# A change to a kernel

A Trainium2 kernel in raw Bass. Each change is traced through the code before it is run; then its result is given, and at the end why.

## The inputs

From the reference program:

~~~python
D_MODEL = 1024
BATCH = 1
SEQ = 1024
DEPTH = 2
N_HEADS = 8
HEAD_DIM = 64
ATT_WIDTH = N_HEADS * HEAD_DIM
POOL_GROUPS = 4
POOL_WIDTH = D_MODEL - ATT_WIDTH
POOL_GROUP_DIM = POOL_WIDTH // POOL_GROUPS
POOL_WINDOWS = (2, 4, 8, 16)
MIX_WIDTH = ATT_WIDTH + POOL_WIDTH
IN_WIDTH = 3 * ATT_WIDTH + POOL_WIDTH
DILATED_BRANCHES = ((128, 1), (512, 4), (2048, 16))
ROT_DIM = HEAD_DIM // 4
ROPE_THETA = 500000.0
N_EXPERT_GROUPS = 4
EXPERTS_PER_GROUP = 4
N_EXPERTS = N_EXPERT_GROUPS * EXPERTS_PER_GROUP
TOP_K_IN_GROUP = 2
D_EXPERT = D_MODEL // 4
RMS_EPS = 1e-6
NEG_INF = -1e30
kernel_name = "hybrid_dilated_attn_pool_hiermoe"
_drawn_inputs = setup_inputs
def setup_inputs(seed: int = 0) -> dict:
    key = jax.random.key(seed)
    ks = jax.random.split(key, 16)
    f32 = jnp.float32
    nrm = lambda k, shape: jax.random.normal(k, shape, dtype=f32)
    return {
        "x": nrm(ks[0], (BATCH, SEQ, D_MODEL)),
        "norm1_gain": 1.0 + 0.02 * nrm(ks[1], (DEPTH, D_MODEL)),
        "w_in": nrm(ks[2], (DEPTH, D_MODEL, IN_WIDTH)) * D_MODEL ** -0.5,
        "q_norm_gain": 1.0 + 0.02 * nrm(ks[3], (DEPTH, HEAD_DIM)),
        "k_norm_gain": 1.0 + 0.02 * nrm(ks[4], (DEPTH, HEAD_DIM)),
        "w_pool": nrm(ks[5], (DEPTH, POOL_GROUPS, POOL_GROUP_DIM, POOL_GROUP_DIM)) * POOL_GROUP_DIM ** -0.5,
        "pool_scale": 1.0 + 0.02 * nrm(ks[6], (DEPTH, POOL_WIDTH)),
        "w_out": nrm(ks[7], (DEPTH, MIX_WIDTH, D_MODEL)) * MIX_WIDTH ** -0.5,
        "norm2_gain": 1.0 + 0.02 * nrm(ks[8], (DEPTH, D_MODEL)),
        "w_group": nrm(ks[9], (DEPTH, D_MODEL, N_EXPERT_GROUPS)) * D_MODEL ** -0.5,
        "b_group": 0.01 * nrm(ks[10], (DEPTH, N_EXPERT_GROUPS)),
        "w_router": nrm(ks[11], (DEPTH, D_MODEL, N_EXPERTS)) * D_MODEL ** -0.5,
        "b_router": 0.01 * nrm(ks[12], (DEPTH, N_EXPERTS)),
        "w_gate": nrm(ks[13], (DEPTH, N_EXPERTS, D_MODEL, D_EXPERT)) * D_MODEL ** -0.5,
        "w_up": nrm(ks[14], (DEPTH, N_EXPERTS, D_MODEL, D_EXPERT)) * D_MODEL ** -0.5,
        "w_down": nrm(ks[15], (DEPTH, N_EXPERTS, D_EXPERT, D_MODEL)) * D_EXPERT ** -0.5,
    }
def setup_inputs(seed=0):
    import zlib
    import numpy as np
    out = dict(_drawn_inputs(seed))
    spreads = {}
    factors = {'q_norm_gain': 6.743, 'k_norm_gain': 8.0, 'b_group': 2.873, 'b_router': 4.261}
    for name, (base, spread) in spreads.items():
        noise = np.random.default_rng([zlib.crc32(name.encode()), seed]).standard_normal(out[name].shape)
        drawn = base * np.exp(spread * noise) if base else spread * noise
        out[name] = __import__('jax').numpy.asarray(drawn.astype(out[name].dtype))
    for name, factor in factors.items():
        out[name] = (out[name] * factor).astype(out[name].dtype)
    return out
~~~

## The kernel

This version passes the check below. Parts that the changes do not touch are left out, as marked.

~~~python
import math
from contextlib import ExitStack
import numpy as np
import concourse.bass as bass
from concourse import mybir
P = 128
DEPTH, SEQ, D = 2, 1024, 1024
HEADS, HD = 8, 64
ATT = HEADS * HD
NG, GD = 4, 128
POOL_WINDOWS = (2, 4, 8, 16)
BRANCHES = ((128, 1), (512, 4), (2048, 16))
ROT, THETA = HD // 4, 500000.0
EG, EPG = 4, 4
NE, FE = EG * EPG, 256
EPS = 1e-6
NEG = -1e30
T = SEQ // P
K = D // P
PAIRS = HEADS // 2
BLOCKS = (2 * SEQ - NE) // P + NE
ROWS = BLOCKS * P
NR = EG + NE
C_MASK, C_ID, C_LOW, C_ONE = 0, SEQ, SEQ + P, SEQ + 2 * P
# ... lines 25 to 59 left out
    both = np.concatenate([cos, cos], 1), np.concatenate([-sin, sin], 1)
# ... lines 61 to 73 left out
def trunk(nc, x, norm1_gain, w_in, q_norm_gain, k_norm_gain, w_pool, pool_scale, w_out,
# ... lines 75 to 80 left out
    with ctx:
        def sb(name, shape, dt=f32):
            return ctx.enter_context(nc.sbuf_tensor(name, shape, dt))
        def sem(name):
            return ctx.enter_context(nc.semaphore(name))
# ... lines 86 to 88 left out
        xr = sb("x_res", [P, T, D])
# ... lines 90 to 104 left out
        AT_A = (arena_start - big_start) // 4
# ... lines 106 to 117 left out
        ps = ctx.enter_context(nc.psum_tensor("ps", [P, 8, 512], f32))
# ... lines 119 to 142 left out
        AT_E, E_GU, E_ALL = AT_V // 2, K * 2 * FE, K * 2 * FE + 2 * D
        assert AT_E + SLOTS * E_ALL <= AT_Q + 4 * SEQ
        w_gu = [big[:, AT_E + i * E_ALL:AT_E + i * E_ALL + E_GU].rearrange("p (k n) -> p k n", k=K)
# ... lines 146 to 173 left out
        xg = [xr[:, 2 + i, :] for i in range(RING)]
        xgT_hi = nc.alloc_sbuf_tensor_at("xgT_hi", [P, D], f32r, offset=xr_start)[:, :].rearrange("p (k n) -> p k n", n=P)
        xgT_lo = nc.alloc_sbuf_tensor_at("xgT_lo", [P, D], f32r, offset=xr_start + 4 * D)[:, :].rearrange("p (k n) -> p k n", n=P)
        HALF_GU = K * 2 * FE // 2
        gu_hi = [part(f"gu_hi{i}", at, HALF_GU) for i, at in enumerate((0, 2 * HALF_GU, AT_A))]
        gu_lo = [part(f"gu_lo{i}", at + HALF_GU, HALF_GU) for i, at in enumerate((0, 2 * HALF_GU, AT_A))]
# ... lines 180 to 185 left out
        y = [xr[:, 2 + RING + i, :] for i in range(RING)]
        ident = cst[:, C_ID:C_ID + P]
# ... lines 188 to 190 left out
        x_ready = sem("x_ready")
# ... lines 192 to 194 left out
        xt_done = sem("xt_done")
# ... lines 196 to 227 left out
        poolT_ready = sem("poolT_ready")
        pool_top = sem("pool_top")
        pool_split = sem("pool_split")
        wo_split = sem("wo_split")
        cat_top = sem("cat_top")
        cat_ready = sem("cat_ready")
        op_done = sem("op_done")
        op_half = sem("op_half")
        x_half = sem("x_half")
        xt2_half = sem("xt2_half")
        h2T_half = sem("h2T_half")
        xtm_half = sem("xtm_half")
        xg_half = sem("xg_half")
        x_upd = sem("x_upd")
        sd2 = sem("sd2")
        xs2_ready = sem("xs2_ready")
        xt2_done = sem("xt2_done")
        h2T_ready = sem("h2T_ready")
        rt_done = sem("rt_done")
        logits = sem("logits")
        ge_ready = sem("ge_ready")
        ge_exp = sem("ge_exp")
        dm_ready = sem("dm_ready")
        dm_exp = sem("dm_exp")
        chosen = sem("chosen")
        ranked = sem("ranked")
        placed = sem("placed")
        counted = sem("counted")
        located = sem("located")
# ... lines 257 to 262 stand in the diff
        may_add = sem("may_add")
        may_clear = sem("may_clear")
        gu_loaded = sem("gu_loaded")
# ... lines 266 to 269 left out
        gu_top = sem("gu_top")
        gu_split = sem("gu_split")
# ... lines 272 to 283 left out
        def upto(l, per_layer, n):
            return l * per_layer + n + BIAS
        def upto_added(l, n):
            return l * (16 * BLOCKS) + 16 * n
        s_id = sem("s_id")
# ... lines 289 to 296 left out
        s_dn = [sem(f"s_dn{i}") for i in range(SLOTS)]
        s_xg = [sem(f"s_xg{i}") for i in range(RING)]
        s_base, s_add = sem("s_base"), sem("s_add")
# ... lines 300 to 305 stand in the diff
        class Chain:
            def __init__(self, eng, s):
                self.eng, self.s, self.n = eng, s, 0
# ... lines 309 to 362 left out
        def first(t):
            return isinstance(t, int) and t == 0
# ... lines 365 to 383 left out
        def R(name, inner=None):
            return places[name].rearrange("p (a b) -> p a b", b=inner) if inner else places[name]
        ROW_PARAMS = ((norm1_gain, G1, K), (norm2_gain, G2, K), (pool_scale, PSC, NG))
        block = ctx.enter_context(nc.Block())
# ... lines 388 to 394 stand in the diff
            def load_in(l, i, c):
                win = w_in[ds(l, 1), :, :].rearrange("a (k p) n -> p (a k) n", p=P)
                for g in range(2):
                    k = slice(g * K // 2, (g + 1) * K // 2)
                    sp.dma_start(raw_in[i][:, k, :], win[:, k, c * 512:(c + 1) * 512]).then_inc(s_win[i][g], 16)
            sp.sem_inc(gu_loaded, BIAS)
# ... lines 401 to 403 left out
            sp.dma_start(cst[:, C_ID + P:C_ALL], consts[:, C_ID + P:C_ALL]).then_inc(s_cst, 16)
# ... lines 405 to 409 left out
            with sp.Fori(0, DEPTH) as l:
                wout = w_out[ds(l, 1), :, :].rearrange("a (k p) n -> p (a k) n", p=P)
                with sp.If(l > 0):
# ... lines 413 to 424 stand in the diff
                    for t in range(2, 2 + RING):
                        sp.dma_start(xr[:, t, :], out[t * P:(t + 1) * P, :]).then_inc(s_again[t], 16)
                    for t in range(2, 2 + RING):
                        sp.wait_ge(s_again[t], l * 16)
                        sp.sem_inc(x_ready, 1)
                    sp.wait_ge(s_add, upto_added(l, 0))
                    sp.sem_inc(s_passed, 1)
                    for t in range(2 + RING, T):
                        sp.dma_start(xr[:, t, :], out[t * P:(t + 1) * P, :]).then_inc(s_again[t], 16)
                    for t in range(2 + RING, T):
                        sp.wait_ge(s_again[t], l * 16)
                        sp.sem_inc(x_ready, 1)
# ... lines 437 to 443 left out
                sp.wait_ge(x_ready, upto(l, T, T))
# ... lines 445 to 453 left out
                def load_gu(e):
                    slot = slot_of(e)
                    for w, c in ((w_gate, 0), (w_up, FE)):
                        sp.dma_start(w_gu[slot][:, :, c:c + FE],
# ... lines 458 to 464 left out
                def report_gu(e):
                    sp.wait_ge(s_gu[slot_of(e)], l * (32 * (NE // SLOTS)) + 32 * (e // SLOTS + 1))
                    sp.sem_inc(gu_loaded, 1)
# ... lines 468 to 472 left out
                sp.wait_ge(cat_ready, upto(l, T, T))
# ... lines 474 to 489 left out
                sp.wait_ge(routed, upto(l, 1, 1))
                sp.sem_inc(s_passed, 1)
                for e in range(SLOTS, NE + 2):
                    if e < NE:
                        ended = sp.value_load(start_i[0:1, e - SLOTS + 1:e - SLOTS + 2], min_val=0, max_val=BLOCKS)
                        sp.wait_ge(gu_split, upto(l, 2 * BLOCKS, 2 * ended))
# ... lines 496 to 508 left out
                with sp.If(l < DEPTH - 1):
                    for i, c in ((0, 0), (1, 2)):
                        ended = sp.value_load(start_i[0:1, NE - 3 + i:NE - 2 + i], min_val=0, max_val=BLOCKS)
                        sp.wait_ge(gu_split, upto(l, 2 * BLOCKS, 2 * ended))
                        sp.sem_inc(s_passed, 1)
# ... lines 514 to 519 stand in the diff
            pool.wait_ge(s_ms, 2)
            for s in (x_ready, pooled, wo_split):
                pool.sem_inc(s, BIAS)
            pool.wait_ge(s_x[0], 16)
            pool.sem_inc(x_ready, 1)
            pool.wait_ge(s_win[0][1], 16)
            pool.dma_start(xr[:, 1, :], x[0, P:2 * P, :]).then_inc(s_x[1], 16)
            pool.wait_ge(s_win[1][1], 16)
            for t in range(2, T):
                pool.dma_start(xr[:, t, :], x[0, t * P:(t + 1) * P, :]).then_inc(s_x[t], 16)
            for t in range(1, T):
                pool.wait_ge(s_x[t], 16)
                pool.sem_inc(x_ready, 1)
            pool.dma_start(cst[:, C_MASK:C_ID], consts[:, C_MASK:C_ID]).then_inc(s_mask, 16)
# ... lines 534 to 539 left out
            with pool.Fori(0, DEPTH) as l:
# ... lines 541 to 549 left out
                def pool_group(g):
# ... lines 551 to 564 left out
                    ins = nc.gpsimd.tensor_tensor(out=u[:, PAD:], in0=src[:, PAD:], in1=u[:, PAD:],
                                                  op=ALU.subtract)
# ... lines 567 to 571 left out
                def split_out(h, lo, hi):
                    raw = w_o[h].rearrange("p k n -> p (k n)")
                    for at in range(lo, hi, 512):
                        c = slice(at, at + 512)
                        ch.link(nc.gpsimd.tensor_copy(w_o_hi[h][:, c], raw[:, c]))
                        ins = nc.gpsimd.tensor_tensor(out=w_o_lo[h][:, c], in0=raw[:, c],
                                                      in1=w_o_hi[h][:, c].bitcast(f32), op=ALU.subtract)
# ... lines 579 to 592 left out
                pool.wait_ge(rows_known, upto(l, 1, 1))
                pool.sem_inc(s_passed, 1)
                def load_rows(j, slot, m):
                    if not first(j):
# ... lines 597 to 626 left out
        def _(a_):
            sc = nc.scalar
# ... lines 629 to 639 left out
            def square_x(l, t, par_):
                a_.wait_ge(x_ready, upto(l, T, t + 1))
# ... lines 642 to 646 left out
            def in_high(l, i, halves=range(2)):
                raw = raw_in[i].rearrange("p k n -> p (k n)")
                for g in halves:
                    c = slice(g * HALF_IN, (g + 1) * HALF_IN)
                    a_.wait_ge(s_win[i][g], l * 16 + 16)
                    sc.activation(w_in_hi[i % 2][:, c], raw[:, c], ACT.Copy).then_inc(win_top, 1)
            def first_gain(l):
                sc.activation(par[:, G1:G1 + K], par_flat[:, ds(l * NPAR + G1, K)], ACT.Copy).then_inc(gain_in, 1)
            square_x(0, 0, 0)
            a_.wait_ge(rows_t, 1)
            for src, at, n in ROW_PARAMS:
                sc.activation(par_all[:, :, at:at + n], ps[:, 7, DEPTH * at:DEPTH * (at + n)]
                              .rearrange("p (l n) -> p l n", l=DEPTH), ACT.Copy).then_inc(rows_in, 1)
# ... lines 660 to 664 left out
            with a_.Fori(0, DEPTH) as l:
                ch.restart()
                a_.wait_ge(x_ready, upto(l, T, 1))
                sc.activation(par[:, K:NPAR], par_flat[:, ds(l * NPAR + K, NPAR - K)], ACT.Copy).then_inc(params, 1)
                def evac_turned(h, t, n):
# ... lines 670 to 673 left out
                    sc.activation(dst, ps[:, bank, :].rearrange("p (a c) -> p a c", c=P), ACT.Copy).then_inc(t_evac, 1)
                def heads(a):
                    return slice(HD * a, HD * (a + 1)), slice(HD * (1 - a), HD * (2 - a))
                def q_top(p, a):
                    own, other = heads(a)
                    sc.activation(q_parts[a][own, :], qT[own, p, :], ACT.Copy).then_inc(q_high_in, 1)
                def k_top(p, a, c=slice(0, SEQ)):
                    own, other = heads(a)
                    sc.activation(k_high[a][own, c], kT[own, p, c], ACT.Copy).then_inc(k_high_in, 1)
                def k_other(p, a):
                    own, other = heads(a)
                    sc.activation(k_high[a][other, :], kT[own, p, :], ACT.Copy).then_inc(k_copied, 1)
                def in_act(t, par_, h):
# ... lines 687 to 695 left out
                    sc.activation(sqz, ps[:, 2 + 2 * par_, :].rearrange("p (h c) -> p h c", c=HD), ACT.Square,
# ... lines 697 to 701 left out
                    sc.activation(st[:, 32:40], st[:, 16:24], ACT.Sqrt).then_inc(sdz, 1)
                    if not first(t):
# ... lines 704 to 706 left out
                    if h and last(t, T):
                        a_.wait_ge(t_evac, upto(l, 3 * T, 3 * T - 2))
                        k_top(0, 0, slice(P, SEQ))
                    a_.wait_ge(z_done, upto(l, 4 * T, 2 * n + 2))
                    src = ps[:, 3 + 2 * par_, :]
                    if h == 0:
                        sc.activation(v[:, t, :], src, ACT.Copy, scale=r).then_inc(v_copied, 1)
                    else:
                        sc.activation(u_nat, src.rearrange("p (g c) -> p g c", g=NG), ACT.Copy,
# ... lines 716 to 725 left out
                k_top(0, 0, slice(0, P))
                evac_turned(1, T - 1, 2)
                def exp(m):
# ... lines 729 to 731 left out
                    sc.activation(pr[m % 3][:, 0:nk], pr[m % 3][:, 0:nk], ACT.Exp, scale=-1.0,
                                  bias=st[:, 64 + m % 16:65 + m % 16],
                                  accum_out=st[:, 80 + m % 16:81 + m % 16]).then_inc(p_ready, 1)
                def att_evac(p, halves=range(2)):
                    for h in halves:
                        a_.wait_ge(at_done, upto(l, 2 * PAIRS, p * 2 + h + 1))
                        sc.activation(attT[:, p, h * 512:(h + 1) * 512], ps[:, 4 + h, :], ACT.Copy).then_inc(at_ev, 1)
                exp(0)
                for m in range(ROWS_A):
# ... lines 741 to 747 left out
                    sc.activation(prT[b][:, 0:nb, :], ps[:, 4, 0:nb * P]
                                  .rearrange("p (a c) -> p a c", c=P), ACT.Copy).then_inc(pt0_ev, 1)
# ... lines 750 to 766 left out
                    elif n == 10:
                        a_.wait_ge(poolT_ready, upto(l, 2 * NG, 2 * NG))
                        sc.activation(pool_hi, poolT[:, :, 0:P], ACT.Copy).then_inc(pool_top, 1)
                ch.restart()
                def store_tokens(t, par_):
                    a_.wait_ge(xs2_ready, upto(l, T, t + 1))
                    a_.dma_start(token_rows[ds(t * P, P), :], xs2[par_]).then_inc(s_tok[par_], 16)
                    a_.dma_start(out[ds(t * P, P), :], xr[:, t, :]).then_inc(s_base_last if last(t, T) else s_base, 16)
                def cat_high(t, par_):
                    if not first(t):
                        a_.wait_ge(op_done, upto(l, T, t - 1))
                    ins = sc.activation(cat_hi[par_][:, 0:4, :], attT[:, :, ds(t * P, P)], ACT.Copy)
                    if not first(t):
                        ins = sc.activation(cat_hi[par_][:, 4:8, :], poolT[:, :, ds(t * P, P)], ACT.Copy)
                    ins.then_inc(cat_top, 1)
                a_.wait_ge(pv_done, upto(l, 16 * PAIRS, 16 * PAIRS))
                att_evac(PAIRS - 1, [0])
                a_.wait_ge(at_ev, upto(l, 2 * PAIRS, 2 * PAIRS - 1))
# ... lines 785 to 793 stand in the diff
                    ch.link(sc.activation(junk2, xr[:, t, :], ACT.Square, accum_out=st[:, par_:par_ + 1]))
                    sc.activation(st[:, 2 + par_:3 + par_], st[:, par_:par_ + 1], ACT.Sqrt,
                                      bias=eps, scale=1.0 / D).then_inc(sd2, 1)
# ... lines 797 to 804 stand in the diff
                    for h, (turned, done) in enumerate(((xtm_half, xg_half), (xtm_done, xg_top))):
                        a_.wait_ge(turned, upto(l, BLOCKS if h else 1, 1))
                        sc.activation(xgT_hi[:, 4 * h:4 * h + 4, :], ps[:, h, :].rearrange("p (k n) -> p k n", n=P),
                                      ACT.Copy).then_inc(done, 1)
                def rows_high(t):
                    a_.wait_ge(xtm_done, upto(l, BLOCKS, t + 1))
                    sc.activation(xgT_hi, ps[:, 0:2, :].rearrange("p a (k n) -> p (a k) n", n=P), ACT.Copy)\
                        .then_inc(xg_top, 1)
                def moe_down(t, slot, m):
                    a_.wait_ge(dn_done, upto(l, BLOCKS, t + 1))
                    if not first(t):
                        a_.wait_ge(s_add, upto_added(l, t))
                        a_.sem_inc(s_passed, 1)
                    sc.activation(y[slot][:, 512:1024], ps[:, 5, :], ACT.Copy).then_inc(y1_ready, 1)
                    a_.sem_inc(may_add, 1)
                def moe_act(t, slot, m):
                    if not last(t, BLOCKS):
                        raw = raw_gu(expert_of(t + 1), 1)
# ... lines 823 to 825 left out
                    if not last(t, BLOCKS):
                        a_.wait_ge(gu_half, upto(l, BLOCKS, t + 1))
                        gu_high(raw, t + 1, (slot + 1) % RING, 1)
                    a_.wait_ge(gu_done, upto(l, BLOCKS, t + 1))
                    sc.activation(sg, ps[:, 2, 0:FE], ACT.Silu).then_inc(silu_done, 1)
# ... lines 831 to 833 left out
                    if not first(t):
                        moe_down(t - 1, *before(slot, m))
                    a_.wait_ge(a_t_done, upto(l, BLOCKS, t + 1))
                    sc.activation(aT, ps[:, 3, 0:FE].rearrange("p (k c) -> p k c", c=P), ACT.Copy).then_inc(aT_ready, 1)
                    if not near_end(t, BLOCKS):
                        a_.wait_ge(gu_loaded, upto(l, NE, e2 + 1))
                        gu_high(raw2, t + 2, (slot + 2) % RING, 0)
                def maybe_down(t, slot, m):
                    with a_.If(used > t):
                        a_.wait_ge(silu_done, upto(l, BLOCKS, t + 1))
                        a_.wait_ge(aT_ready, upto(l, BLOCKS, t + 1))
                        if not last(t, BLOCKS):
                            a_.wait_ge(gu_split, upto(l, 2 * BLOCKS, 2 * t + (4 if near_end(t, BLOCKS) else 5)))
# ... lines 847 to 855 left out
                def maybe_act(t, slot, m):
                    with a_.If(used > t):
                        moe_act(t, slot, m)
                    with a_.Else():
                        maybe_down(t - 1, *before(slot, m))
                        a_.sem_inc(silu_done, 1)
                        a_.sem_inc(aT_ready, 1)
# ... lines 863 to 871 stand in the diff
                sc.activation(R("e2"), R("dm"), ACT.Exp).then_inc(dm_exp, 1)
                a_.wait_ge(routed, upto(l, 1, 1))
                a_.sem_inc(s_passed, 1)
# ... lines 875 to 884 left out
                raw = raw_gu(e1, 0)
                a_.wait_ge(gu_loaded, upto(l, NE, e1 + 1))
                gu_high(raw, 1, 1, 0)
                def skip_act(t, m, n):
# ... lines 889 to 891 left out
                    a_.sem_inc(gu_top, halves_ahead(t, n))
# ... lines 893 to 896 left out
                with a_.If(l < DEPTH - 1):
                    ch.restart()
                    sc.activation(st[:, 158:159], eps, ACT.Sqrt)
# ... lines 900 to 906 left out
                    square_x(l + 1, 0, 0)
        @block.vector
        def _(dve):
# ... lines 910 to 916 stand in the diff
            def rsqrt(ss, sd, r, tmp, scale):
                ch.link(ve.tensor_scalar(tmp, ss, scale, EPS, ALU.mult, ALU.add))
                ch.link(ve.reciprocal(r, sd))
# ... lines 920 to 927 left out
            def gain1_high(l, n):
                dve.wait_ge(xt_done, upto(l, TURNS, turns_to(n)))
# ... lines 930 to 935 left out
            def gain1_low(l, n):
                hi, lo = hT_hi[tile_of(n) % 2], hT_lo[tile_of(n) % 2]
                dve.wait_ge(hT_top, upto(l, TURNS, turns_to(n)))
                for k in range(K):
                    ins = ve.scalar_tensor_tensor(out=lo[:, k, :], in0=ps[:, k // 4, (k % 4) * P:(k % 4 + 1) * P],
                                                  scalar=par[:, G1 + k:G1 + k + 1], in1=hi[:, k, :].bitcast(f32),
                                                  op0=ALU.mult, op1=ALU.subtract)
# ... lines 943 to 946 left out
            def in_low(l, i, halves=range(2)):
                raw = raw_in[i].rearrange("p k n -> p (k n)")
                for g in halves:
                    c = slice(g * HALF_IN, (g + 1) * HALF_IN)
                    dve.wait_ge(win_top, upto(l, 8, 2 * i + g + 1))
                    ve.tensor_tensor(out=w_in_lo[i % 2][:, c], in0=raw[:, c],
                                     in1=w_in_hi[i % 2][:, c].bitcast(f32), op=ALU.subtract).then_inc(win_split, 1)
            def first_q_low(l):
                dve.wait_ge(q_high_in, upto(l, 2 * PAIRS, 1))
                ve.tensor_tensor(out=q_parts[0][HD:P, :], in0=qT[0:HD, 0, :],
                                 in1=q_parts[0][0:HD, :].bitcast(f32), op=ALU.subtract)
# ... lines 958 to 972 left out
            def norm_qk(l, t, par_, h):
# ... lines 974 to 988 left out
                if not first(t):
# ... lines 990 to 1017 left out
            with dve.Fori(0, DEPTH) as l:
# ... lines 1019 to 1071 left out
                def mixed(n):
                    g, h = n // 2, n % 2
                    dve.wait_ge(pm_done, upto(l, 2 * NG, n + 1))
                    ve.tensor_scalar(poolT[:, g, 512 * h:512 * h + 512], ps[:, 2 * h + 1, :],
                                     par[:, PSC + g:PSC + g + 1], None, ALU.mult).then_inc(poolT_ready, 1)
# ... lines 1077 to 1079 left out
                for m in range(ROWS_A):
# ... lines 1081 to 1089 left out
                    if m == ROWS_A - 4:
                        dve.wait_ge(pool_top, upto(l, 1, 1))
                        ve.tensor_tensor(out=pool_lo, in0=poolT[:, :, 0:P], in1=pool_hi.bitcast(f32),
                                         op=ALU.subtract).then_inc(pool_split, 1)
# ... lines 1094 to 1101 left out
                def add_bias(t, par_):
# ... lines 1103 to 1105 left out
                    ve.scalar_tensor_tensor(out=R("lg", NR)[:, ds(t, 1), :],
# ... lines 1107 to 1109 left out
                                            op1=ALU.add).then_inc(logits, 1)
                def last_half(h):
                    c = slice(512 * h, 512 * (h + 1))
                    return ve.tensor_tensor(out=xr[:, T - 1, c], in0=ps[:, 2 + h, :], in1=xr[:, T - 1, c], op=ALU.add)
                def last_gain(h):
                    c = slice(4 * h, 4 * h + 4)
                    return ve.tensor_tensor(out=h2T[1][:, c, :], in0=ps[:, 4 + h, :].rearrange("p (a c) -> p a c", c=P),
                                            in1=spread(par[:, G2 + 4 * h:G2 + 4 * h + 4], P), op=ALU.mult)
                def gain2(t, par_):
                    dve.wait_ge(xt2_done, upto(l, T, t + 1))
                    ve.tensor_copy(h2T[par_], ps[:, 4:6, :].rearrange("p a (k n) -> p (a k) n", n=P)).then_inc(h2T_ready, 1)
                def cat_low(t, par_):
                    dve.wait_ge(cat_top, upto(l, T, t + 1))
                    for c, src in ((0, attT), (4, poolT))[0:1 if first(t) else 2]:
                        ins = ve.tensor_tensor(out=cat_lo[par_][:, c:c + 4, :], in0=src[:, :, ds(t * P, P)],
                                               in1=cat_hi[par_][:, c:c + 4, :].bitcast(f32), op=ALU.subtract)
                    ins.then_inc(cat_ready, 1)
# ... lines 1127 to 1134 left out
                def choose(t):
                    dve.wait_ge(logits, upto(l, T, t + 1))
# ... lines 1137 to 1148 left out
                    ve.scalar_tensor_tensor(out=R("M", NE)[:, t, :].rearrange("p (g e) -> p g e", e=EPG), in0=places,
                                            scalar=2.0, in1=group, op0=ALU.is_lt, op1=ALU.mult).then_inc(chosen, 1)
# ... lines 1151 to 1154 left out
                    dve.wait_ge(chosen, upto(l, T, t + 1))
# ... lines 1156 to 1161 left out
                def place(a, b):
# ... lines 1163 to 1167 left out
                    dve.sem_inc(placed, n)
# ... lines 1169 to 1175 left out
                                                    op0=ALU.mult, op1=ALU.add))
                    for k in range(2):
                        ins = ve.tensor_tensor(out=in_row[k][:, a:b, :], in0=spread(row[:, :, k], P),
# ... lines 1179 to 1184 stand in the diff
                    if not first(t):
                        gain2(t - 1, 1 - par_)
# ... lines 1187 to 1192 stand in the diff
                        last_gain(0).then_inc(h2T_half, 1)
                        dve.wait_ge(op_done, upto(l, T, t + 1))
                        last_half(1).then_inc(x_upd, 1)
                        dve.wait_ge(xt2_done, upto(l, T, t + 1))
                        last_gain(1).then_inc(h2T_ready, 1)
                    else:
                        dve.wait_ge(op_done, upto(l, T, t + 1))
                        ve.tensor_tensor(out=xr[:, t, :], in0=ps[:, 2 * par_:2 * par_ + 2, :].rearrange("p a c -> p (a c)"),
                                         in1=xr[:, t, :], op=ALU.add).then_inc(x_upd, 1)
# ... lines 1202 to 1208 left out
                    ve.scalar_tensor_tensor(out=xs2[par_], in0=xr[:, t, :], scalar=r, in1=gain2_row,
                                            op0=ALU.mult, op1=ALU.mult).then_inc(xs2_ready, 1)
                    if not (first(t) or last(t, T)):
# ... lines 1212 to 1217 left out
                dve.wait_ge(xs2_ready, upto(l, T, T))
# ... lines 1219 to 1233 left out
                ve.tensor_tensor(out=in_block, in0=R("tmp2", 32), in1=spread(cst[:, C_TOK:C_TOK + 2 * T], 32),
                                 op=ALU.mult).then_inc(located, 1)
                gl, el = lg[:, :, 0:EG], lg[:, :, EG:NR]
                ch.link(ve.tensor_reduce(R("gm"), gl, AX.X, ALU.max))
                ch.link(ve.tensor_tensor(out=R("ge", EG), in0=gl, in1=spread(R("gm"), EG), op=ALU.subtract))
                dve.sem_inc(ge_ready, 1)
                dve.wait_ge(listed, upto(l, 1, 1))
                ve.tensor_scalar(row_tok[:, :], ps[:, 2, 0:32], -1.0, float(SEQ), ALU.mult, ALU.add).then_inc(rows_known, 1)
# ... lines 1242 to 1248 left out
                ve.tensor_scalar(block_e[:, :], R("bef"), -1.0, None, ALU.add).then_inc(routed, 1)
                dve.wait_ge(routed, upto(l, 1, 1))
                dve.wait_ge(rows_known, upto(l, 1, 1))
# ... lines 1252 to 1255 left out
                tt(R("dm"), R("m12", 2)[:, :, 1], R("m12", 2)[:, :, 0], ALU.subtract)
                dve.sem_inc(dm_ready, 1)
                ch.link(ve.tensor_scalar(R("spare"), ps[:, 2, 0:32], 0.0, None, ALU.is_equal))
# ... lines 1259 to 1277 stand in the diff
                dve.wait_ge(dm_exp, upto(l, 1, 1))
                ch.link(ve.tensor_scalar(R("rd"), R("e2"), 1.0, None, ALU.add))
# ... lines 1280 to 1304 left out
                gu_low(raw_gu(e1, 0), 1, 1, 0)
# ... lines 1306 to 1311 left out
                def moe_dve(t, slot, m):
                    if first(t):
                        raw, raw2 = raw_gu(e1, 1), raw_gu(e2, 0)
                    elif not last(t, BLOCKS):
                        raw = raw_gu(expert_of(t + 1), 1)
                        if not near_end(t, BLOCKS):
                            raw2 = raw_gu(expert_of(t + 2), 0)
                    if not (first(t) or last(t, BLOCKS)):
                        gu_low(raw, t + 1, (slot + 1) % RING, 1)
# ... lines 1321 to 1325 left out
                    if first(t):
                        gu_low(raw, t + 1, (slot + 1) % RING, 1)
                    if not first(t):
                        y_evac(t - 1, *before(slot, m))
                    if not near_end(t, BLOCKS):
                        gu_low(raw2, t + 2, (slot + 2) % RING, 0)
# ... lines 1332 to 1341 left out
                def maybe_dve(t, slot, m):
                    with dve.If(used > t):
                        moe_dve(t, slot, m)
                    with dve.Else():
                        maybe_evac(t - 1, *before(slot, m))
                        if not last(t, BLOCKS):
                            dve.sem_inc(xgT_ready, 1)
                            dve.sem_inc(gu_split, 1 if near_end(t, BLOCKS) else 2)
                        dve.sem_inc(a_ready, 1)
                def skip_dve(t, m, n):
                    maybe_evac(t - 1, 0, m)
                    dve.sem_inc(xgT_ready, rows_ahead(t, n))
                    dve.sem_inc(gu_split, halves_ahead(t, n))
# ... lines 1355 to 1372 left out
        def _(pe):
            te = nc.tensor
            for s in (xt_done, z_done, tqk_done, s_done, pt0_done, pt1_done, pv_done, at_done, pm_done,
                      op_done, op_half, xt2_half, xtm_half, xt2_done, rt_done, ranked, counted, listed, gates_listed, xtm_done, gu_done, gu_half, a_t_done, dn_done):
                pe.sem_inc(s, BIAS)
            pe.wait_ge(s_id, 16)
            def transposes(bank, srcs):
                for i, src in enumerate(srcs):
                    ins = te.transpose(ps[:, bank + i // 4, (i % 4) * P:(i % 4 + 1) * P], src, ident)
                return ins
            def idle_turns(bank, n):
                for i in range(n):
                    te.transpose(ps[:, bank, (i % 4) * P:(i % 4 + 1) * P], ident, ident)
            def cols(ap, n):
                return [ap[:, i * P:(i + 1) * P] for i in range(n)]
            def xt(l, n):
                if n < T:
                    pe.wait_ge(x_ready, upto(l, T, n + 1))
                transposes(0, cols(xr[:, tile_of(n), :], K)).then_inc(xt_done, 1)
            xt(0, 0)
            pe.wait_ge(s_rows, 3 * 16)
            te.transpose(ps[:, 7, 0:DEPTH * GQK], par_rows, ident[0:DEPTH * GQK, 0:DEPTH * GQK]).then_inc(rows_t, 1)
            with pe.Fori(0, DEPTH) as l:
# ... lines 1396 to 1417 left out
                def turn(h, t, par_):
# ... lines 1419 to 1421 left out
                    transposes(6, cols(zr, 4)).then_inc(tqk_done, 1)
# ... lines 1423 to 1507 left out
                for m in range(ROWS_A):
                    if m + 2 < ROWS_A:
                        if 3 <= (m + 2) // T < 7 and (m + 2) % T in (4, 5):
                            pe.wait_ge(poolT_ready, upto(l, 2 * NG, 2 * ((m + 2) // T - 3) + m % T - 1))
# ... lines 1512 to 1536 left out
                pe.wait_ge(pool_split, upto(l, 1, 1))
# ... lines 1538 to 1541 left out
                def rank(t):
                    pe.wait_ge(chosen, upto(l, T, t + 1))
# ... lines 1544 to 1548 left out
                def xt2(t, par_):
                    pe.wait_ge(xs2_ready, upto(l, T, t + 1))
                    if not first(t):
                        pe.wait_ge(h2T_ready, upto(l, T, t))
                    transposes(4, cols(xs2[par_], K)).then_inc(xt2_done, 1)
                def router(t, par_, ks=range(K)):
                    if ks[-1] == K - 1:
                        pe.wait_ge(h2T_ready, upto(l, T, t + 1))
# ... lines 1557 to 1562 left out
                def out_pe(t, par_, m):
                    if first(t):
                        pe.wait_ge(s_wr, DEPTH * 2 * 16)
                    else:
                        pe.wait_ge(x_upd, upto(l, T, t - 1))
                    pe.wait_ge(cat_top, upto(l, T, t + 1))
                    att_ks = range(K // 2) if first(t) else range(K)
                    project(t, par_, 0, (0, 1), att_ks, opens=not first(t))
                    pe.wait_ge(cat_ready, upto(l, T, t + 1))
                    ins = project(t, par_, 0, (2,), att_ks, closes=True)
                    if last(t, T):
                        ins.then_inc(op_half, 1)
                    if first(t):
# ... lines 1576 to 1580 left out
                    if last(t, T):
                        project(t, par_, 1, (0,), range(K), opens=True)
                        pe.wait_ge(logits, upto(l, T, t - 1))
                        pe.wait_ge(placed, upto(l, T, t - 3))
# ... lines 1585 to 1587 left out
                        pe.wait_ge(x_half, upto(l, 1, 1))
                        transposes(4, cols(xr[:, T - 1, 0:512], 4)).then_inc(xt2_half, 1)
                        project(t, par_, 1, (2,), range(K), closes=True).then_inc(op_done, 1)
                    else:
                        project(t, par_, 1, (0, 1, 2), range(K), opens=True, closes=True).then_inc(op_done, 1)
                        if not first(t):
                            pe.wait_ge(logits, upto(l, T, t - 1))
                            if t >= 4:
                                pe.wait_ge(placed, upto(l, T, t - 3))
# ... lines 1597 to 1601 left out
                pe.wait_ge(placed, upto(l, T, T - 3))
                pe.wait_ge(h2T_half, upto(l, 1, 1))
                router(T - 1, 1, range(K // 2))
                pe.wait_ge(x_upd, upto(l, T, T))
                transposes(5, cols(xr[:, T - 1, 512:1024], 4)).then_inc(xt2_done, 1)
                rank(T - 2)
                router(T - 1, 1, range(K // 2, K))
                pe.wait_ge(chosen, upto(l, T, T))
# ... lines 1610 to 1612 left out
                pe.wait_ge(located, upto(l, 1, 1))
# ... lines 1614 to 1617 left out
                def xtm(t, slot, m):
                    pe.wait_ge(s_xg[slot], l * (16 * USES[slot]) + 16 * (m + 1))
                    if first(t):
                        pe.wait_ge(routed, upto(l, 1, 1))
                    else:
                        pe.wait_ge(xgT_ready, upto(l, BLOCKS, t))
                    rows = cols(xg[slot], K)
                    if first(t):
# ... lines 1626 to 1628 left out
                        transposes(0, rows).then_inc(xtm_done, 1)
                def weights(t):
                    e = pe.value_load(block_e[0:1, ds(t, 1)], min_val=0, max_val=NE - 1)
# ... lines 1632 to 1637 stand in the diff
                        pe.wait_ge(gu_split, upto(l, 2 * BLOCKS, 2 * t + h + 1))
                        i = (2 * slot + h) % 3
                        for n, (a, b) in enumerate(((xgT_hi, gu_hi[i]), (xgT_hi, gu_lo[i]), (xgT_lo, gu_hi[i]))):
# ... lines 1641 to 1649 left out
                def down(t):
                    pe.wait_ge(aT_ready, upto(l, BLOCKS, t + 1))
                    if not first(t):
# ... lines 1653 to 1670 left out
                def moe_pe(t, slot, m):
                    if first(t):
# ... lines 1673 to 1678 left out
                    if first(t):
# ... lines 1680 to 1682 left out
                    if not first(t):
                        down(t - 1)
                    pe.wait_ge(a_ready, upto(l, BLOCKS, t + 1))
                    transposes(3, cols(act, 2)).then_inc(a_t_done, 1)
# ... lines 1687 to 1713 left out
                    pe.sem_inc(dn_done, n - 1)
                block_steps(pe, used, moe_pe, maybe_pe, skip_pe)
                maybe_down(BLOCKS - 1)
# ... lines 1717 to 1726 stand in the diff
    import concourse.bacc as bacc
    from concourse.bass_utils import run_bass_kernel_spmd
    nc = bacc.Bacc("TRN2", target_bir_lowering=False, num_devices=1)
    arrays = {n: np.ascontiguousarray(inputs[n]) for n in _INS}
    arrays["consts"] = shape_constants()
# ... lines 1732 to 1737 left out
~~~

## The check

Each version is built for the chip and then run in the instruction-level simulator with its race detector on. The run must end, and the outputs must be finite and agree with the reference within bounds. A version can fail by a data race, a semaphore race, a deadlock, NaN or inf, wrong values, a read of memory that it has not written, or a refusal by the build. The simulator fills memory that was never written with NaN and refuses most reads of bytes that still belong to an earlier tile. The race detector takes semaphore waits and drains, with what follows from them, as order. Queue order serves between TensorE's matmuls and transposes, except in the row-tile case below; on another engine it does not order a compute instruction's write after an earlier compute instruction's read, whatever the distance. It also counts as data races, when nothing orders them, two engines on one PSUM bank and 32-partition quadrant, reads included; two matmuls from different row tiles of one tiling mode into one bank and quadrant; and two Pool instructions in which different Q7 cores both read or both write the same 16 partitions, the cores being counted from each operand's start partition. A wait on an engine's compute instruction covers its earlier compute instructions. Most reads of SBUF or PSUM bytes last written under another tensor's name are refused, padding included.

## Change 1, to the kernel above

~~~diff
--- before.py
+++ after.py
@@ -257,6 +257,7 @@
         listed = sem("listed")
         rows_known = sem("rows_known")
         routed = sem("routed")
+        places_known = sem("places_known")
         gate_parts = sem("gate_parts")
         gates_listed = sem("gates_listed")
         spare_may = sem("spare_may")
@@ -300,6 +301,8 @@
         s_base_last = sem("s_base_last")
         s_gain2 = sem("s_gain2")
         s_again = [sem(f"s_again{t}") for t in range(T)]
+        s_first = [sem(f"s_first{h}") for h in range(2)]
+        first_half = sem("first_half")
         s_ms = sem("s_ms")
         s_dve, s_act, s_pool = sem("s_dve"), sem("s_act"), sem("s_pool")
         USES = [(BLOCKS + RING - 1 - i) // RING for i in range(RING)]
@@ -388,7 +391,6 @@
         @block.sync
         def _(sp):
             sp.dma_start(xr[:, 0, :], x[0, 0:P, :]).then_inc(s_x[0], 16)
-            sp.dma_start(ident, consts[:, C_ID:C_ID + P]).then_inc(s_id, 16)
             for src, at, n in ROW_PARAMS:
                 sp.dma_start(par_rows[DEPTH * at:DEPTH * (at + n), :], src.rearrange("l (k p) -> (l k) p", p=P))\
                     .then_inc(s_rows, 16)
@@ -413,12 +415,17 @@
                     used = sp.value_load(start_i[0:1, NE:NE + 1], min_val=2 * SEQ // P, max_val=BLOCKS)
                     sp.wait_ge(s_add, upto_added(0, used))
                     sp.sem_inc(s_passed, 1)
-                    for t in range(2):
-                        sp.dma_start(xr[:, t, :], out[t * P:(t + 1) * P, :]).then_inc(s_again[t], 16)
+                    for h in range(2):
+                        c = slice(512 * h, 512 * (h + 1))
+                        sp.dma_start(xr[:, 0, c], out[0:P, c]).then_inc(s_first[h], 16)
+                    sp.dma_start(xr[:, 1, :], out[P:2 * P, :]).then_inc(s_again[1], 16)
                     sp.sem_inc(spare_may, 1)
-                    for t in range(2):
-                        sp.wait_ge(s_again[t], l * 16)
-                        sp.sem_inc(x_ready, 1)
+                    sp.wait_ge(s_first[0], l * 16)
+                    sp.sem_inc(first_half, 1)
+                    sp.wait_ge(s_first[1], l * 16)
+                    sp.sem_inc(x_ready, 1)
+                    sp.wait_ge(s_again[1], l * 16)
+                    sp.sem_inc(x_ready, 1)
                     for i in range(RING):
                         sp.wait_ge(s_xg[i], l * (16 * USES[i]))
                         sp.sem_inc(s_passed, 1)
@@ -514,6 +521,7 @@
                         load_in((l + 1) % DEPTH, i, c)
         @block.gpsimd
         def _(pool):
+            pool.dma_start(ident, consts[:, C_ID:C_ID + P]).then_inc(s_id, 16)
             ch = Chain(pool, s_pool)
             nc.gpsimd.memset(st[:, 159:160], EPS).then_inc(s_ms, 1)
             nc.gpsimd.memset(start_i[:, :], BLOCKS).then_inc(s_ms, 1)
@@ -785,9 +793,17 @@
                 cat_high(0, 0)
                 att_evac(PAIRS - 1, [1])
                 a_.wait_ge(at_ev, upto(l, 2 * PAIRS, 2 * PAIRS))
+                def gu_high(raw, t, slot, h):
+                    sc.activation(gu_hi[(2 * slot + h) % 3], raw, ACT.Copy).then_inc(gu_top, 1)
+                def first_expert(h):
+                    return w_gu[2][:, h * K // 2:(h + 1) * K // 2, :].rearrange("p k n -> p (k n)")
                 def out_act(t, par_, m):
                     if not last(t, T):
                         cat_high(t + 1, 1 - par_)
+                    else:
+                        a_.wait_ge(gu_loaded, upto(l, NE, 1))
+                        a_.wait_ge(op_half, upto(l, 1, 1))
+                        gu_high(first_expert(0), 0, 0, 0)
                     a_.wait_ge(x_upd, upto(l, T, t + 1))
                     if not (first(t) or last(t, T)):
                         store_tokens(t - 1, 1 - par_)
@@ -797,8 +813,6 @@
                 steps(a_, T, out_act, ch)
                 store_tokens(T - 2, T % 2)
                 store_tokens(T - 1, (T - 1) % 2)
-                def gu_high(raw, t, slot, h):
-                    sc.activation(gu_hi[(2 * slot + h) % 3], raw, ACT.Copy).then_inc(gu_top, 1)
                 def expert_of(t):
                     return a_.value_load(block_e[0:1, ds(t, 1)], min_val=0, max_val=NE - 1)
                 def first_rows_high():
@@ -863,9 +877,7 @@
                         if not last(t, BLOCKS):
                             a_.sem_inc(gu_top, 1 if near_end(t, BLOCKS) else 2)
                             a_.sem_inc(xg_top, 1)
-                a_.wait_ge(gu_loaded, upto(l, NE, 1))
-                for h in range(2):
-                    gu_high(w_gu[2][:, h * K // 2:(h + 1) * K // 2, :].rearrange("p k n -> p (k n)"), 0, 0, h)
+                gu_high(first_expert(1), 0, 0, 1)
                 a_.wait_ge(ge_ready, upto(l, 1, 1))
                 sc.activation(R("ee"), R("ge"), ACT.Exp).then_inc(ge_exp, 1)
                 a_.wait_ge(dm_ready, upto(l, 1, 1))
@@ -910,7 +922,7 @@
             ve = nc.vector
             ch = Chain(dve, s_dve)
             for s in (staged, win_split, r_ready, hT_top, hT_ready, var_ready, zqk_free, qk_ready, sm_ready, pt1_ev, o_ev,
-                      poolT_ready, pool_split, cat_ready, x_half, h2T_half, x_upd, xs2_ready, h2T_ready, logits, ge_ready, dm_ready, chosen, placed, located, rows_known, routed,
+                      poolT_ready, pool_split, cat_ready, x_half, h2T_half, x_upd, xs2_ready, h2T_ready, logits, ge_ready, dm_ready, chosen, placed, located, rows_known, routed, places_known,
                       xgT_ready, a_ready, y0_ready, gate_parts, gu_split):
                 dve.sem_inc(s, BIAS)
             ch.link(ve.memset(wr_all[:, DEPTH * K * NR:], 0.0))
@@ -1179,6 +1191,13 @@
                                                in1=cst[:, C_JJ:C_JJ + P].unsqueeze(1).to_broadcast([P, n, P]),
                                                op=ALU.is_equal)
                     ch.link(ins)
+                def gu_low(raw, t, slot, h):
+                    dve.wait_ge(gu_top, upto(l, 2 * BLOCKS, 2 * t + h + 1))
+                    i = (2 * slot + h) % 3
+                    ve.tensor_tensor(out=gu_lo[i], in0=raw, in1=gu_hi[i].bitcast(f32), op=ALU.subtract)\
+                        .then_inc(gu_split, 1)
+                def first_expert(h):
+                    return w_gu[2][:, h * K // 2:(h + 1) * K // 2, :].rearrange("p k n -> p (k n)")
                 def out_dve(t, par_, m):
                     if not last(t, T):
                         cat_low(t + 1, 1 - par_)
@@ -1187,6 +1206,7 @@
                     if last(t, T):
                         dve.wait_ge(op_half, upto(l, 1, 1))
                         last_half(0).then_inc(x_half, 1)
+                        gu_low(first_expert(0), 0, 0, 0)
                         add_bias(t - 1, 1 - par_)
                         choose(t - 1)
                         dve.wait_ge(xt2_half, upto(l, 1, 1))
@@ -1259,19 +1279,14 @@
                 tt(R("spare"), R("spare"), cst[:, C_SPARE:C_SPARE + 32], ALU.mult)
                 ch.link(ve.scalar_tensor_tensor(out=row_dst[:, :], in0=R("spare"), scalar=float(SEQ), in1=ps[:, 2, 0:32],
                                                 op0=ALU.add, op1=ALU.subtract))
-                def gu_low(raw, t, slot, h):
-                    dve.wait_ge(gu_top, upto(l, 2 * BLOCKS, 2 * t + h + 1))
-                    i = (2 * slot + h) % 3
-                    ve.tensor_tensor(out=gu_lo[i], in0=raw, in1=gu_hi[i].bitcast(f32), op=ALU.subtract)\
-                        .then_inc(gu_split, 1)
+                dve.sem_inc(places_known, 1)
                 def expert_of(t):
                     return dve.value_load(block_e[0:1, ds(t, 1)], min_val=0, max_val=NE - 1)
                 def rows_evac(t):
                     dve.wait_ge(xg_top, upto(l, BLOCKS, t + 1))
                     ve.tensor_tensor(out=xgT_lo, in0=ps[:, 0:2, :].rearrange("p a (k n) -> p (a k) n", n=P),
                                      in1=xgT_hi.bitcast(f32), op=ALU.subtract).then_inc(xgT_ready, 1)
-                for h in range(2):
-                    gu_low(w_gu[2][:, h * K // 2:(h + 1) * K // 2, :].rearrange("p k n -> p (k n)"), 0, 0, h)
+                gu_low(first_expert(1), 0, 0, 1)
                 dve.wait_ge(ge_exp, upto(l, 1, 1))
                 ch.link(ve.tensor_reduce(R("gs"), R("ee", EG), AX.X, ALU.add))
                 ch.link(ve.reciprocal(R("pt"), R("gs")))
@@ -1632,6 +1647,8 @@
                     pe.wait_ge(dn_loaded, upto(l, NE, e + 1))
                     return ((e + 2) % SLOTS) * E_ALL + AT_E
                 def gate_up(t, slot):
+                    if first(t):
+                        pe.wait_ge(places_known, upto(l, 1, 1))
                     for h in range(2):
                         if first(t) and h:
                             pe.wait_ge(xg_top, upto(l, BLOCKS, 1))
@@ -1717,10 +1734,13 @@
                 with pe.If(l < DEPTH - 1):
                     pe.wait_ge(s_add, upto_added(0, used))
                     pe.sem_inc(s_passed, 1)
-                    idle_turns(6, 24)
+                    idle_turns(6, 18)
                     pe.wait_ge(xgT_ready, upto(l + 1, BLOCKS, 0))
                     pe.sem_inc(s_passed, 1)
-                    xt(l + 1, 0)
+                    pe.wait_ge(first_half, 1)
+                    transposes(0, cols(xr[:, 0, 0:512], 4))
+                    pe.wait_ge(x_ready, upto(l + 1, T, 1))
+                    transposes(1, cols(xr[:, 0, 512:1024], 4)).then_inc(xt_done, 1)
 _INS = ["x", "norm1_gain", "w_in", "q_norm_gain", "k_norm_gain", "w_pool", "pool_scale", "w_out", "norm2_gain",
         "w_group", "b_group", "w_router", "b_router", "w_gate", "w_up", "w_down"]
 def kernel(**inputs):
~~~

### Trace

1. The diff, in order.
 - New semaphores `places_known`, `s_first[0..1]` and `first_half`.
 - The `ident` load moves from sync to the head of the gpsimd block, still on `s_id`.
 - Sync at l=1 loads `xr[:,0,:]` as two 512-column halves on `s_first[h]`, raises `first_half` after half 0 and `x_ready` after half 1, then handles tile 1.
 - Scalar: `gu_high` is defined earlier. The first half of expert 0 is copied in the last `out_act`, after waits on `gu_loaded` and `op_half`; the other half stays after the token stores.
 - Vector: `gu_low` is defined earlier. Half 0 runs in the last `out_dve` after `last_half(0)`; half 1 stays. `places_known` is raised after `row_dst`.
 - Tensor: `gate_up` for t=0 waits on `places_known`; 18 idle turns replace 24; the l+1 tile 0 transposes are split into banks 0 and 1.

2. Does `ident` still have a covered first read? The only writer is now `pool.dma_start(ident, ...).then_inc(s_id, 16)`, and PE has `pe.wait_ge(s_id, 16)` before its transposes. Source and destination are the same as before, so no cast appears. A software-generated DMA posts the full 16 once landed, as the Trainium skill's page "DMA: Bandwidth & Descriptors" says. This closes for the printed readers.

3. Tile 0 reload at l=1. Half 0 is `out[0:P, 0:512]` into `xr[:,0,0:512]`, half 1 is columns 512:1024. Both are issued after `s_add` reaches `upto_added(0, used)`, as the old whole-tile load was. `s_first[0]` gets 16 once; the wait is `l*16` = 16. `first_half` then becomes 1 by its only increment. `x_ready` rises once after `s_first[1]`, once after `s_again[1]`, then by the later tiles. The total stays at 8 for the layer. Each semaphore has one DMA, so partial increments of two transfers cannot mix.

4. PE at the end of l=0: wait `first_half` >= 1, four transposes into bank 0, wait `x_ready` >= 8+1+BIAS, four into bank 1 with `xt_done`. The old call did `transposes(0, cols(..., 8))`, with blocks 0-3 in bank 0 and 4-7 in bank 1. The placement and the single `xt_done` increment match. Banks 0 and 1 were last read by vector `rows_evac` and scalar `rows_high`; the retained `xgT_ready` wait at `upto(1, BLOCKS, 0)` covers the first, and that op waited for `xg_top`, so it covers the second. Bytes of tile 0 earlier held `xgT_hi`, but both halves are rewritten under `x_res` before the reads. PE is at l=0 while sync is in l=1; sync needs `s_add` and other things PE has already produced by `dn_done`. No new cycle is printed.

5. Which bytes does the early `gu_high` write? `HALF_GU` = 8*512/2 = 2048 fp32. `gu_hi[0]` is big[0:2048] and `gu_lo[0]` is big[2048:4096]; slot 0, h 0 gives i = 0. `gu_hi[1]` starts at 4096 and is written at the old place. An output-weight half holds 8*512 = 4096 words, so the 4096 words written early have the size of one half's array. The placement of `w_o_hi`, `w_o_lo`, `cat_hi` and `xs2` is left out.

6. Is the release strong enough? For t=7 PE runs `project(t, par_, 0, (0,1), ...)`, then `project(t, par_, 0, (2,), ..., closes=True)` with `op_half`. TensorE matmuls complete in program order, so `op_half` shows that all reads of output half 0's weights, every tile included, have ended. Scalar waits on `op_half` before writing `gu_hi[0]`; vector also waited on it before `last_half(0)`. The remaining projection is column half 1. If big[0:4096] is weight half 0, this closes exactly; the wait on `op_half` rather than `op_done` agrees with that reading, but the layout is not printed.

7. Raw data for the early step: `w_gu[2][:, 0:4, :]`. Scalar waits `gu_loaded` at 1 for layer l; vector's `gu_low` waits `gu_top` at `2*0+0+1` = 1, raised by that scalar copy, hence after the load. The second copies wait nothing on `gu_loaded`, but scalar has already passed that wait earlier in its stream. Vector waits `gu_top` = 2. Scalar raises h 0, then h 1, so counts per layer are unchanged. Operands keep their shapes and start at partition 0.

8. Can the early waits form a cycle? In step 7 scalar stands at `gu_loaded`, then `op_half`. `op_half` needs `cat_top` 8 (step 6 of scalar), `cat_ready` 8 (step 6 of vector) and `x_upd` 6. All come before. Vector in step 7 does `gain2(6)`, which needs `xt2_done` 7 and thus `xs2_ready` 7 from step 6; scalar's square for tile 6 was issued in its step 6. `x_half` is raised before `gu_low`, so PE can go on to `op_done`. PE's waits on `logits` at 6 and `placed` at 4 refer to older vector work. What must not happen is sync needing `x_upd` 8 or `xs2_ready` 8 before it reports expert 0. Printed, sync waits `cat_ready` 8 and later `routed`; the report of expert 0 is in omitted lines. `cat_ready` 8 itself is reachable from step 6. A cycle is not shown, only not excluded.

9. What did `gu_split` carry that it no longer does? Formerly its first increment came after vector's reads of bank 2 for `spare` and `row_dst`. `gate_up` writes bank 2 (scalar reads `ps[:,2,0:FE]`). Now `gu_split` 1 can be raised before those reads. The new `pe.wait_ge(places_known, upto(l,1,1))` stands before any gate matmul at t=0. `dve.sem_inc(places_known, 1)` follows `ch.link(...)`, the same form as `ge_ready` after a link. A bare sequencer increment is not completion by itself; the chain's wait must be inside `link`, whose body is left out, and the passing `ge_ready` signal depends on that same wait. The second `gu_split` increment is on an instruction after `row_dst`. BIAS for `places_known` is added in vector's list, matching `upto`.

10. Does pool's scatter still see `row_dst`? `may_add` follows `dn_done`, which follows gating and hence `places_known`. Sync's `gu_split` waits use `2*ended`, so one block demands 2, the second half included.

11. Weighing: the riskiest new access is scalar's write to `gu_hi[0]` during the last projection; `a_.wait_ge(op_half, upto(l, 1, 1))` is the line that closes it. Remaining risks are the hidden arena layout (a race) and the hidden place of the expert 0 report (a hang). The displaced bank 2 ordering was restored by `places_known`. The forecast is a pass.

Verdict before the run: it passes the check (chance of passing: 77 in 100).

### Result

The version passed the check. It also gave the right result on a Trainium2 chip.

## Why change 1 passed

A near version failed with a data race:

~~~text
PsumBankConflict: PSUM bank conflict (core 0): PE WRITE(ps) and the earlier DVE READ(ps) both use PSUM bank 2, partitions 0-31, and nothing orders them: the earlier instruction is DVE instruction #845 and engine PE is only synchronized with DVE instructions through #842.
[cut]
~~~

From that version to this one:

~~~diff
--- before.py
+++ after.py
@@ -258,4 +258,5 @@
         rows_known = sem("rows_known")
         routed = sem("routed")
+        places_known = sem("places_known")
         gate_parts = sem("gate_parts")
         gates_listed = sem("gates_listed")
@@ -922,5 +923,5 @@
             ch = Chain(dve, s_dve)
             for s in (staged, win_split, r_ready, hT_top, hT_ready, var_ready, zqk_free, qk_ready, sm_ready, pt1_ev, o_ev,
-                      poolT_ready, pool_split, cat_ready, x_half, h2T_half, x_upd, xs2_ready, h2T_ready, logits, ge_ready, dm_ready, chosen, placed, located, rows_known, routed,
+                      poolT_ready, pool_split, cat_ready, x_half, h2T_half, x_upd, xs2_ready, h2T_ready, logits, ge_ready, dm_ready, chosen, placed, located, rows_known, routed, places_known,
                       xgT_ready, a_ready, y0_ready, gate_parts, gu_split):
                 dve.sem_inc(s, BIAS)
@@ -1279,4 +1280,5 @@
                 ch.link(ve.scalar_tensor_tensor(out=row_dst[:, :], in0=R("spare"), scalar=float(SEQ), in1=ps[:, 2, 0:32],
                                                 op0=ALU.add, op1=ALU.subtract))
+                dve.sem_inc(places_known, 1)
                 def expert_of(t):
                     return dve.value_load(block_e[0:1, ds(t, 1)], min_val=0, max_val=NE - 1)
@@ -1646,4 +1648,6 @@
                     return ((e + 2) % SLOTS) * E_ALL + AT_E
                 def gate_up(t, slot):
+                    if first(t):
+                        pe.wait_ge(places_known, upto(l, 1, 1))
                     for h in range(2):
                         if first(t) and h:
~~~

The change lets `gu_split` reach its first value for the layer early, because `gu_low(first_expert(0), 0, 0, 0)` now runs in the last `out_dve`. Before the change, both `gu_low` calls stood after VectorE's reads of `ps[:, 2, 0:32]` for `spare` and `row_dst`. PE's `gu_split` wait in `gate_up` therefore also ordered its first write to bank 2 after those reads. ScalarE's `ps[:, 2, 0:FE]` in the Silu shows that the gate output lies in bank 2.

The near version lacks exactly the `places_known` lines. Its message names a PE write and the earlier DVE read #845 on bank 2, with PE synchronized only through #842. The message does not name the source line; #845 is likely the `spare` or the `row_dst` read.

Here `dve.sem_inc(places_known, 1)` follows the linked `row_dst` instruction, and `pe.wait_ge(places_known, upto(l, 1, 1))` precedes every gate matmul at t=0. The `BIAS` increment on VectorE matches `upto`. The rule is that two engines on one bank and quadrant must be ordered; it is in the message and in the Trainium skill's page "PSUM — Partial Sum Buffer". A bare increment does not signal completion by itself, so the order rests on the wait in `ch.link`, whose body is left out. The passes in the simulator and on the chip agree with it.

The trace in hindsight. The forecast was right. Step 9 decided it: it found the bank 2 order that `gu_split` used to carry and closed it with `places_known`. Recounted: `HALF_GU` is 8*2*256/2 = 2048; `gu_hi[0]` and `gu_lo[0]` fill big[0:4096]; `x_ready` at l=1 gains 1 + 1 + 6 = 8; the last `out_pe` waits for `x_upd` 6, `logits` 6 and `placed` 4.

Step 11 ranks the `gu_hi[0]` write first, while the near run shows bank 2 as a place that breaks. Steps 5 and 6 rest on the unprinted arena layout, step 8 on the unprinted report of expert 0, and step 9 on the body of `link`. The pass settles the hang doubt of step 8 and shows no race in steps 5 and 6 for the checked run.

To carry over. When part of a producer's work moves earlier and raises a semaphore sooner, list the other reads that its old position placed before that increment, PSUM bank reads above all, and find the wait that now orders each of them before the consumer's write.
